# A change to a kernel

A Trainium2 kernel in raw Bass. Each change is traced through the code before it is run; then its result is given, and at the end why.

## The inputs

From the reference program:

~~~python
D_MODEL = 1024
BATCH = 1
SEQ = 1024
DEPTH = 1
DEC_BATCH = 8
DEC_SEQ = 1
PAST_LEN = 1024
PAGE_SIZE = 128
HEAD_DIM = 64
A_HEADS = 8
A_KV_HEADS = 4
A_GROUP = A_HEADS // A_KV_HEADS
D_ATTN = A_HEADS * HEAD_DIM
IDX_HEADS = 8
IDX_DIM = 64
TOPK_MAX = 256
Q_BLOCK = 128
N_BUCKETS = 32
MAX_DISTANCE = 128
H_HEADS = 8
H_KEY = 64
H_VAL = 64
D_HKEY = H_HEADS * H_KEY
D_HGRN = H_HEADS * H_VAL
HG_CHUNK = 64
D_MIX = D_ATTN + D_HGRN
EPS = 1e-6
SPLIT_WIDTHS = (D_ATTN, A_KV_HEADS * HEAD_DIM, A_KV_HEADS * HEAD_DIM, D_ATTN,
                IDX_HEADS * IDX_DIM, IDX_HEADS, IDX_DIM,
                D_HKEY, D_HKEY, D_HGRN, D_HGRN)
D_IN = sum(SPLIT_WIDTHS)
kernel_name = 'hymba_dsa_hgrn2_step'
F32 = jnp.float32
_drawn_inputs = setup_inputs
def setup_inputs(seed: int = 0) -> dict:
    key = jax.random.key(seed)
    ks = jax.random.split(key, 16)
    n_pages = PAST_LEN // PAGE_SIZE
    n_pool = (DEC_BATCH * n_pages * 5) // 4
    nrm = jax.random.normal
    page_table = jax.random.permutation(ks[0], n_pool)[:DEC_BATCH * n_pages]
    page_table = page_table.reshape(DEC_BATCH, n_pages).astype(jnp.int32)
    return {
        'x_prompt': nrm(ks[1], (BATCH, SEQ, D_MODEL), F32),
        'x_sample': nrm(ks[2], (DEC_BATCH, DEC_SEQ, D_MODEL), F32),
        'cache_k': nrm(ks[3], (DEPTH, n_pool, PAGE_SIZE, A_KV_HEADS, HEAD_DIM), F32),
        'cache_v': nrm(ks[4], (DEPTH, n_pool, PAGE_SIZE, A_KV_HEADS, HEAD_DIM), F32),
        'cache_ik': nrm(ks[5], (DEPTH, n_pool, PAGE_SIZE, IDX_DIM), F32),
        'state_hgrn': 0.5 * nrm(ks[6], (DEPTH, DEC_BATCH, H_HEADS, H_KEY, H_VAL), F32),
        'page_table': page_table,
        'rel_bias': 0.5 * nrm(ks[7], (N_BUCKETS, A_HEADS), F32),
        'ln_g': 1.0 + 0.1 * nrm(ks[8], (DEPTH, D_MODEL), F32),
        'w_in': nrm(ks[9], (DEPTH, D_MODEL, D_IN), F32) * D_MODEL ** -0.5,
        'q_norm_g': 1.0 + 0.1 * nrm(ks[10], (DEPTH, HEAD_DIM), F32),
        'k_norm_g': 1.0 + 0.1 * nrm(ks[11], (DEPTH, HEAD_DIM), F32),
        'hgrn_lb': nrm(ks[12], (DEPTH + 1, D_HKEY), F32),
        'hgrn_norm_g': 1.0 + 0.1 * nrm(ks[13], (DEPTH, H_VAL), F32),
        'w_out': nrm(ks[14], (DEPTH, D_MIX, D_MODEL), F32) * D_MIX ** -0.5,
    }
def setup_inputs(seed=0):
    import zlib
    import numpy as np
    out = dict(_drawn_inputs(seed))
    spreads = {}
    factors = {'rel_bias': 3.125, 'q_norm_g': 8.0}
    for name, (base, spread) in spreads.items():
        noise = np.random.default_rng([zlib.crc32(name.encode()), seed]).standard_normal(out[name].shape)
        drawn = base * np.exp(spread * noise) if base else spread * noise
        out[name] = __import__('jax').numpy.asarray(drawn.astype(out[name].dtype))
    for name, factor in factors.items():
        out[name] = (out[name] * factor).astype(out[name].dtype)
    return out
~~~

## The kernel

This version passes the check below. Parts that the changes do not touch are left out, as marked.

~~~python
import numpy as np
import concourse.bass as bass
from concourse import mybir
from contextlib import ExitStack
F32 = mybir.dt.float32
F32R = mybir.dt.float32r
BF16 = mybir.dt.bfloat16
F16 = mybir.dt.float16
I32 = mybir.dt.int32
ACT = mybir.ActivationFunctionType
ALU = mybir.AluOpType
AX = mybir.AxisListType
P = 128
D = 1024
KC = D // P
T = 1024
NT = T // P
SB = 8
TT = T + SB
PAST = 1024
# ... lines 21 to 23 left out
AH, KVH, IH, HH = 8, 4, 8, 8
# ... lines 25 to 31 left out
UW = 256
# ... lines 33 to 36 left out
BR = SB * AH
def rows(i):
    return P if i < NT else SB
CHUNKS = [(0, 384), (384, 384), (768, 264)]
UNITS = [("iq", 0), ("iq", 1), ("ix", 0), ("hg", 0), ("hv", 0), ("hv", 1),
         ("hg", 1), ("gh", 0), ("k", 0), ("hg", 2), ("gh", 1), ("q", 0),
         ("hg", 3), ("ga", 0), ("q", 1), ("ga", 1), ("v", 0)]
NU = len(UNITS)
NUO = D // UW
# ... lines 46 to 58 left out
JOB0 = [0]
for _u in range(NU + NUO):
    JOB0.append(JOB0[-1] + len(jobs(_u)))
PJ = 4
# ... lines 63 to 68 left out
def hymba_step(nc, x_prompt, x_sample, w_main, w_ix, cache_kt, cache_v, cache_ikt, state, pages,
# ... lines 70 to 72 left out
    with ExitStack() as ctx:
# ... lines 74 to 92 left out
        def ge(eng, s, v):
            if v > 0:
                eng.wait_ge(s, v)
        IDN = sb("ident", [P])
        ANR = sb("antidiagonal_r", [P], F32R)
# ... lines 98 to 156 left out
        SCS = sb("scores_sample", [PAST + 32])
# ... lines 158 to 168 left out
        IQS = sb("iqT_stack", [IH, T - 2 * P], F32R)
        IA = sb("ikT_high_low", [T], F32R)
        IB = sb("ikT_low_high", [T], F32R)
# ... lines 172 to 176 left out
        STG = sb("stage", [2, UW])
# ... lines 178 to 187 left out
        NQ = sb("norm_rows", [2, UW])
        SQ = sb("norm_sq", [UW])
        JA, IKN, _e = over(H0, ("square_junk", [D], F32), ("ik_rows", [NT + 1, 2, HD], F32))
        IK0 = _e
        IKT, IQP, _e = over(IK0, ("index_keys_T", [2, PAST], F32), ("iq_padded", [4, BR], F32))
        assert _e <= H0 + 8192 + 10240
        RSM, _e = over(H0, ("relu_sample", [PAST + 1], F32))
        BRAW, _e = over(XR0, ("bias_raw", [AH, NEAR], F32))
        A0 = XR0 + 33024
        QPD, KNW, PSM, PTP, PTN, VN1, OSM, SMR, _e = over(
            A0, ("q_padded", [2, SB, BR], F32), ("k_new_T", [2, SB], F32), ("prob_sample", [PAST + 8], F32),
            ("prob_T", [NPG, BR], F32), ("prob_new", [BR], F32), ("v_new", [SB, UW], F32),
            ("out_by_head", [SB, UW], F32), ("sample_rows", [768], F32))
        assert _e <= XR0 + 66048
        S0T, VBT, QHP, _e = over(H0, ("state_in", [SB, NG, HD], F32), ("v_spread", [SB, NG, HD], F32),
                                 ("hq_padded", [SB * NG, BR], F32))
# ... lines 204 to 207 left out
        SQM, XRS, YST, _e = over(_e, ("mix_sq", [512], F32), ("x_res", [2, UW], F32), ("y_rows", [2, UW], F32))
        assert _e <= R0_ + 8192, (_e, R0_)
        PSA = ctx.enter_context(nc.psum_tensor("psum", [P, 8 * 512], F32))
        def ps(bank, n=512, r=P, r0=0, o=0):
            return PSA[r0:r, bank * 512 + o:bank * 512 + o + n]
# ... lines 213 to 234 left out
        def x_rows(i):
            return x_prompt[0, i * P:(i + 1) * P, :] if i < NT else x_sample[:, 0, :]
# ... lines 237 to 243 stand in the diff
        BUILD = {0: [0, 1]}
        for t in range(1, NT):
            BUILD[AH * (t - 1) + 3] = [2 * t]
            BUILD[AH * (t - 1) + 5] = [2 * t + 1]
        def load_weights(sp, u):
            w = width(u)
            for h in range(2):
                n = 2 * u + h
                ge(sp, s["wl_done"], n - 1)
                src = w_ix[h] if u == UIX else w_main[u if u < UIX else u - 1, h]
                sp.dma_start(WR[:, h, :, 0:w], src).then_inc(s[f"w_in{h}"], 16)
        def split_w(gp, u):
            w = width(u)
            for h in range(2):
                gp.wait_ge(s[f"w_in{h}"], 16 * (u + 1))
                if u < NU:
# ... lines 260 to 263 left out
            if u < NU:
                gp.wait_ge(s["wg_done"], 2 * u + 2)
            for h in range(2):
                gp.wait_ge(s["wh_done"], 2 * u + h + 1)
                gp.tensor_tensor(WL[:, u % 2, 4 * h:4 * h + 4, 0:w], WR[:, h, :, 0:w],
# ... lines 269 to 275 stand in the diff
            for x in range(2):
                sp.wait_ge(s[f"stg_out{x}"], ALLS[x])
                sp.wait_ge(s[f"nq_out{x}"], ALLN[x])
            sp.dma_start(VT[:, :, :], v_prompt[0, 0].rearrange("(t p) h d -> p t (h d)", p=P)).then_inc(s["kv_in"], 16)
            def load_rows(i):
                ge(sp, s["b_pe"], 2 * (i - 1))
# ... lines 282 to 288 left out
            sp.wait_ge(s["out_done"], 64)
# ... lines 290 to 325 left out
            for u in (NU, NU + 1):
                load_weights(sp, u)
            def load_mix(i):
                ge(sp, s["mix_done"], i - 1)
                for dst, src in ((HOR, d_ho), (HGR, d_gh), (AGR, d_ga)):
                    sp.dma_start(dst[0:rows(i), i % 2, :], src[row0(i):row0(i) + rows(i), :])\
                        .then_inc(s[f"mix_in{i % 2}"], 16)
            sp.wait_ge(s["ks_pe"], SB)
            sp.wait_ge(s["ho_out"], 16 * NG)
            load_mix(0)
            load_mix(1)
            sp.wait_ge(s["vs_act"], 1)
# ... lines 338 to 340 left out
            sp.wait_ge(s["aos_out"], 64)
            sp.dma_start(AO[0:SB, NT, :], d_ao).then_inc(s["aos_in"], 16)
# ... lines 343 to 350 stand in the diff
                c = slice(u * UW, (u + 1) * UW)
                return a[0, i * P:(i + 1) * P, c] if i < NT else b[:, 0, c]
            def load_res(n):
                ge(sp, s["y_add"], n - 1)
                sp.dma_start(XRS[0:rows(n % (NT + 1)), n % 2, :], y_part(n, x_prompt, x_sample))\
# ... lines 356 to 362 stand in the diff
                sp.dma_start(y_part(n, y_prompt, y_sample), YST[0:rows(n % (NT + 1)), n % 2, :])\
# ... lines 364 to 369 stand in the diff
        def gp_tail(gp, link):
            gp.wait_ge(s["h0_in"], 16 * (1 + 2 * SB))
# ... lines 372 to 375 left out
            gp.tensor_tensor(S0T[:, :, :, :], S0T[:, :, :, :], VBT[:, :, :, :], ALU.add).then_inc(s["hs_gp"], 1)
            link(gp.memset(QHP[:, :, :], 0.0))
            w = SB * NG * BR
            for hh in range(2):
                link(gp.tensor_scalar(bass.AP(QHP, hh * HD * w + hh, [[w, HD], [NG * BR + 8, SB], [BR + 2, NG]]),
                                      bass.AP(QSS, hh * HD * NG * SB, [[NG * SB, HD], [1, SB], [SB, NG]]),
                                      1.0, 0.0, ALU.mult, ALU.add))
# ... lines 383 to 385 left out
            def gain(i):
                r = rows(i)
# ... lines 388 to 390 left out
            split_w(gp, NU)
            split_w(gp, NU + 1)
            for i in range(NT + 1):
                gain(i)
# ... lines 395 to 401 stand in the diff
                i = n // 2
                c = slice(i * P, (i + 1) * P)
# ... lines 404 to 413 left out
            for m in range(NA + 1):
                for n in BUILD.get(m, []):
                    build(n)
                if m < NA:
# ... lines 418 to 420 left out
                    ge(act, s["p_pe"], m - 2)
# ... lines 422 to 424 left out
                if m1 >= 0 and m1 % 2 == 0:
                    w = P * (m1 // AH + 1)
                    act.wait_ge(s["p_pe"], m1 + 1)
                    ge(act, s["v_pe"], m1 - 1)
# ... lines 429 to 433 left out
            for blk in range(2):
                act.activation(KNW[:, blk, :], ps(6, SB, o=32 + 8 * blk), ACT.Copy)
                for kv2 in range(2):
                    for g in range(2):
                        o = 512 * blk + 4 * blk + 2 * kv2 + g
                        last = act.activation(qpd[kv2 * HD:(kv2 + 1) * HD, o:512 * (blk + 1):BR + 8],
# ... lines 440 to 442 left out
            act.activation(PSM[0:BR, 0:PAST + 1], ps(0, PAST + 1, BR), ACT.Exp, scale=HD ** -0.5, bias=NB[0:BR, 0:1],
                           accum_out=RS[0:BR, 0, 0:1]).then_inc(s["ks_exp"], 1)
            act.wait_ge(s["pt_pe"], 1)
            act.activation(PTP[:, :, :], ps(4, 512).rearrange("p (g n) -> p g n", n=BR), ACT.Copy)
            act.activation(PTN[0:1, :], ps(5, BR, 1), ACT.Copy).then_inc(s["pt_act"], 1)
            act.wait_ge(s["hs_pe"], 1)
            act.activation(HOSM[0:BR, :], ps(6, HD, BR, o=256), ACT.Copy).then_inc(s["hs_act"], 1)
            act.wait_ge(s["vs_pe"], SB)
            act.activation(OSM[0:SB, :, :].rearrange("p b n -> p (b n)"), ps(0, 4 * 512, SB), ACT.Copy)\
                .then_inc(s["vs_act"], 1)
            high_w(NU)
            high_w(NU + 1)
            def mix_square(i):
                r = rows(i)
                act.wait_ge(s[f"mix_in{i % 2}"], 48 * (i // 2 + 1))
                ge(act, s["mix_sum"], i)
# ... lines 459 to 478 left out
        def dve_tail(dve, link):
# ... lines 480 to 493 left out
            for m in range(NA + 2):
# ... lines 495 to 502 left out
                if 0 <= m1 < NA and m1 % 2 == 1:
                    w = P * (m1 // AH + 1)
                    dve.wait_ge(s["p_pe"], m1 + 1)
                    ge(dve, s["v_pe"], m1 - 1)
# ... lines 507 to 518 left out
            link(dve.reduce_max(MX[0:BR, 0:1], ps(0, PAST + 1, BR), axis=AX.X))
            dve.tensor_scalar(NB[0:BR, 0:1], MX[0:BR, 0:1], -HD ** -0.5, None, ALU.mult).then_inc(s["ks_max"], 1)
            dve.wait_ge(s["ks_exp"], 1)
            link(dve.reciprocal(RI[0:BR, 0:1], RS[0:BR, 0, 0:1]))
            dve.tensor_scalar(PSM[0:BR, 0:PAST + 1], PSM[0:BR, 0:PAST + 1], RI[0:BR, 0:1], None, ALU.mult)\
                .then_inc(s["ks_norm"], 1)
            def mix_sum(i):
                r = rows(i)
# ... lines 527 to 529 left out
            def mix_rows(i):
                r, sl = rows(i), i % 2
                ge(dve, s["mt_pe"], 2 * (i - 1))
# ... lines 533 to 541 left out
            def mix_low(i):
                for h in range(2):
                    n = 2 * i + h
                    dve.wait_ge(s["mt_h"], n + 1)
                    src = ps(6 + n % 2).rearrange("p (k t) -> p k t", t=P)[:, :, 0:rows(i)]
# ... lines 547 to 552 stand in the diff
                if i < NT:
# ... lines 554 to 566 stand in the diff
                pe.wait_ge(s[f"qr_in{sl}"], 48 * (i // 2 + 1))
                ge(pe, s["b_l"], n)
                for j in range(4):
# ... lines 570 to 572 left out
            def scores(m):
# ... lines 574 to 581 left out
                ge(pe, s["s_exp"], m - 1)
                bank = 2 * (m % 2)
                q = QS[:, h, t * P:(t + 1) * P]
                for c0 in range(0, w, 512):
                    n = min(512, w - c0)
                    pe.matmul(ps(bank, n, o=c0), q, KA[:, h // 2, c0:c0 + n], start=True, stop=False)
                    for kb in (t - 1, t):
                        if kb >= 0 and c0 <= kb * P < c0 + n:
                            for half in (BH, BL):
                                pe.matmul(ps(bank, P, o=kb * P), ANR[:, :], half[:, h, (kb - t + 1) * P:(kb - t + 2) * P],
                                          start=False, stop=False)
                    if t >= 2:
                        pe.matmul(ps(bank, n, o=c0), IDB[:, :], MSK[:, 2 * SC0[t] + c0:2 * SC0[t] + c0 + n],
                                  start=False, stop=False)
                    elif c0 <= t * P < c0 + n:
                        pe.matmul(ps(bank, P, o=t * P), IDB[:, :], TRI[:, :], start=False, stop=False)
                    last = pe.matmul(ps(bank, n, o=c0), q, KB[:, h // 2, c0:c0 + n], start=False, stop=True)
# ... lines 599 to 601 left out
            def transposes(m):
                pe.wait_ge(s["s_exp"], m + 1)
                if m >= 1:
                    evacuated(m - 1)
                for b in range(m // AH + 1):
                    last = pe.transpose(ps(4, P, o=b * P), PB[:, m % 3, b * P:(b + 1) * P], IDN[:, :])
                last.then_inc(s["p_pe"], 1)
            def values(m):
                t, h = m // AH, m % AH
                evacuated(m)
                if h == 0:
                    ge(pe, s["ao_done"], t)
# ... lines 614 to 617 left out
            pe.wait_ge(s["kv_in"], 16)
            scores(0)
# ... lines 620 to 628 stand in the diff
                last = pe.transpose(ps(6, SB, o=8 * j), SMR[0:SB, j * P:(j + 1) * P], IDN[0:SB, 0:SB])
            last.then_inc(s["sm_pe"], 1)
            pe.wait_ge(s["sm_act"], 1)
            pe.wait_ge(s["masks"], 7)
            for b in range(SB):
                pe.wait_ge(s[f"kc_in{b % 2}"], 128 * (b // 2 + 1))
                for blk in range(2):
                    q = QPD[:, blk, b, :]
                    first, final = b == 0 and blk == 0, b == SB - 1 and blk == 1
                    for c in range(2):
                        pe.matmul(ps(c, 512, BR), q, KS_[:, b % 2, blk, c * 512:(c + 1) * 512], start=first, stop=final)
                    last = pe.matmul(ps(2, 1, BR), q, KNW[:, blk, b:b + 1], start=first, stop=final)
                    if first:
                        for c, w in ((0, 512), (1, 512), (2, 1)):
                            pe.matmul(ps(c, w, BR), E8B[0:8, :], MSKS[0:8, c * 512:c * 512 + w], start=False, stop=False)
                        pe.matmul(ps(1, P, BR, o=512 - P), E8H[0:8, :], UT[0:8, P - 1:2 * P - 1], start=False, stop=False)
                        pe.matmul(ps(2, 1, BR), E8H[0:8, :], UT[0:8, 2 * P - 1:2 * P], start=False, stop=False)
                last.then_inc(s["ks_pe"], 1)
            pe.wait_ge(s["ks_norm"], 1)
            for g in range(NPG):
                pe.transpose(ps(4, BR, o=g * BR), PSM[0:BR, g * P:(g + 1) * P], IDN[0:BR, 0:BR])
            pe.transpose(ps(5, BR, 1), PSM[0:BR, PAST:PAST + 1], IDN[0:BR, 0:BR]).then_inc(s["pt_pe"], 1)
            for n in range(SB * NG):
                last = pe.matmul(ps(6, HD, BR, o=256), QHP[:, n, :], S0T[:, n // NG, n % NG, :], start=n == 0,
# ... lines 653 to 655 left out
            for b in range(SB):
                pe.wait_ge(s[f"vc_in{b % 2}"], 128 * (b // 2 + 1))
                dst = ps(b // 2, UW, SB, o=b % 2 * UW)
                for g in range(NPG):
# ... lines 660 to 666 stand in the diff
                    ge(pe, s["mt_l"], n - 1)
                    for k in range(4):
# ... lines 669 to 677 stand in the diff
                             (QG[:, :], q_g), (KG[:, :], k_g), (HNG[:, :], hn_g), (PT_[0:1, :], pages),
                             (E8[0:8, :], c_e8[0]), (E8H[0:8, :], c_e8[1]), (OH[0:32, :], c_oh), (REL[0:32, :], rel),
                             (INM[:, :, :], c_masks[:, 0:256]), (BM[:, :], c_masks[:, 256:384]),
                             (HM[0:BR, :], c_masks[0:BR, 384:400]), (TRF[:, :], c_masks[:, 400:528]), (ANT[:, :], c_masks[:, 528:656])):
                sp.dma_start(dst, src).then_inc(s["const_in"], 16)
            NCONST = 17 * 16
            def load_x(g):
                for i in range(3 * g, 3 * g + 3):
                    if i >= 6:
                        ge(sp, s["xt_t"], 2 * (i - 5))
                    sp.dma_start(XB[0:rows(i), i % 6, :], x_rows(i)).then_inc(s[f"x_in{g}"], 16)
            def load_index_keys(b):
                slot = (b // 2) % 2
                if b >= 4:
                    ge(sp, s["samp_pe"], b // 2 - 1)
# ... lines 693 to 702 left out
            ge(sp, s["const_in"], NCONST)
# ... lines 704 to 707 left out
            for u in range(NU):
                kind, a = UNITS[u]
                if u + 2 < NU + NUO and u + 2 < NU:
                    load_weights(sp, u + 2)
                if u == UIX:
                    ge(sp, s["job_act"], JOB0[u + 1])
                    sp.dma_start(ik_prompt[0, 0].rearrange("(t p) d -> p t d", p=P), IKN[:, 0:NT, 0, :])\
                        .then_inc(s["out_done"], 16)
                    sp.dma_start(ik_sample[0, :, 0, :], IKN[0:SB, NT, 0, :]).then_inc(s["out_done"], 16)
                    for b in range(4, SB):
                        load_index_keys(b)
                    ge(sp, s["tab_act"], 1)
                    sp.dma_start(d_ut.ap(), UT[0:AH, :]).then_inc(s["tab_out"], 16)
                for i in range(NT + 1):
                    n = JOB0[u] + i
                    if kind in STAGED:
                        ge(sp, s["stg_act"], staged + 1)
# ... lines 725 to 728 left out
                        else:
                            dst = dst[row0(i):row0(i) + rows(i), a * UW:(a + 1) * UW]
                        sp.dma_start(dst, STG[0:rows(i), staged % 2, :]).then_inc(s[f"stg_out{staged % 2}"], 16)
                        staged += 1
                    if u in NORMED:
                        ge(sp, s["nq_done"], normed + 1)
# ... lines 735 to 737 left out
                        else:
                            dst = d_q[row0(i):row0(i) + rows(i), a * UW:(a + 1) * UW]
                        sp.dma_start(dst, NQ[0:rows(i), normed % 2, :]).then_inc(s[f"nq_out{normed % 2}"], 16)
# ... lines 741 to 751 left out
            for hh in range(2):
                sp.dma_start(s_prompt[0, 0].rearrange("(j a) k v -> a k j v", a=2)[hh],
                             ST[hh * HD:(hh + 1) * HD, :, hh * HD:(hh + 1) * HD]).then_inc(s["out_done"], 16)
            sp_tail(sp)
        @block.gpsimd
        def _(gp):
# ... lines 758 to 767 left out
            def prep(j):
                u = HGU[j]
                gp.wait_ge(s["job_act"], JOB0[u + 1])
# ... lines 771 to 776 left out
                gp.tensor_scalar(QB[:, :], QB[:, :], HD ** -0.5, 0.0, ALU.mult, ALU.add).then_inc(s["f_gp"], 1)
# ... lines 778 to 780 left out
                gp.tensor_scalar(HK[:, :], FB[:, :], -1.0, 1.0, ALU.mult, ALU.add).then_inc(s["f_gp"], 1)
                gp.tensor_scalar(KSS[:, j, :], FS[:, j, :], -1.0, 1.0, ALU.mult, ALU.add).then_inc(s["f_gp"], 1)
# ... lines 783 to 799 left out
                gp.tensor_scalar(DE[:, 0, :], b8[:, :, P - 1], 1.0, 0.0, ALU.mult, ALU.add).then_inc(s["d_gp"], 1)
# ... lines 801 to 813 left out
            def chunk(j, c):
# ... lines 815 to 822 left out
                gp.tensor_tensor(ST[:, j, :], ST[:, j, :], TMP[:, n % 2, :], ALU.add).then_inc(s["st_gp"], 1)
            def norm(r, i, gain):
# ... lines 825 to 827 left out
                gp.tensor_tensor(q, q, rep(gain[0:rows(i), :], 4), ALU.mult).then_inc(s["nq_done"], 1)
            split_w(gp, 0)
            normed = 0
            for u in range(NU):
                if u + 1 < NU:
                    split_w(gp, u + 1)
                if u == UIX:
                    for t in range(2, NT):
                        gp.wait_ge(s["sc_acc"], IH * (t - 1))
# ... lines 837 to 839 left out
                    gp.wait_ge(s["samp_sc"], 1)
                    gp.wait_ge(s["sc_pe"], IH * 6)
                    gp.wait_ge(s["tab_pe"], 1)
                    gp.wait_ge(s["out_done"], 32)
# ... lines 844 to 859 left out
        def _(act):
# ... lines 861 to 867 left out
            act.activation(ANR[:, :], ANT[:, :], ACT.Copy)
# ... lines 869 to 872 left out
            def squares(g):
                act.wait_ge(s[f"x_in{g}"], 48)
                for i in range(3 * g, 3 * g + 3):
                    r = rows(i)
                    ge(act, s["ss_done"], i)
# ... lines 878 to 884 left out
            def high_x(g):
                for i in range(3 * g, 3 * g + 3):
                    for h in range(2):
                        n = 2 * i + h
                        act.wait_ge(s["xt_t"], n + 1)
                        src = ps(6 + n % 2).rearrange("p (k t) -> p k t", t=P)[:, :, 0:rows(i)]
                        act.activation(XH[:, 4 * h:4 * h + 4, row0(i):row0(i) + rows(i)], src, ACT.Copy)\
                            .then_inc(s["xt_h"], 1)
# ... lines 893 to 901 stand in the diff
                    else:
                        act.wait_ge(s[f"w_in{h}"], 16 * (u + 1))
# ... lines 904 to 916 left out
            def chunk_a(j, c):
                n = NT * j + c
                act.wait_ge(s["a_pe"], n + 1)
                ge(act, s["o_pe"], n - 1)
# ... lines 921 to 925 left out
            def chunk_b(j, c):
                n = NT * j + c
                act.wait_ge(s["u_pe"], n + 1)
                ge(act, s["st_gp"], n - 1)
# ... lines 930 to 932 left out
                if c == 0:
                    ge(act, s["ho_out"], 16 * j)
# ... lines 935 to 944 left out
            def evac(u, q):
                kind, a = UNITS[u]
                form, i, c = jobs(u)[q]
                n = JOB0[u] + q
                act.wait_ge(s["job_pe"], n + 1)
                bank = n % PJ
                r = rows(i) if form == "N" else P
                if kind == "iq":
# ... lines 953 to 956 left out
                    act.activation(IQS[0:HD, 2 * j, dst], ps(bank, hi - lo, HD, o=lo), ACT.Copy)
                    last = act.activation(IQS[HD:P, 2 * j + 1, dst], ps(bank, hi - lo, P, HD, lo), ACT.Copy)
                    if c == 2:
                        act.wait_ge(s["init_gp"], 1)
                        iqp = IQP[:, :, :].rearrange("p a b -> p (a b)")
                        for hh in range(2):
                            for b2 in range(2):
                                last = act.activation(
                                    iqp[b2 * HD:(b2 + 1) * HD, 8 * b2 + 2 * j + hh:4 * BR:BR + 16],
# ... lines 966 to 978 left out
                elif kind == "hv":
                    last = act.activation(HV[0:r, i, a * UW:(a + 1) * UW], ps(bank, UW, r), ACT.Copy)
                elif kind in STAGED:
                    g = staged[0]
                    ge(act, s[f"stg_out{g % 2}"], 16 * (g // 2))
                    act.activation(STG[0:r, g % 2, :], ps(bank, UW, r),
# ... lines 985 to 988 left out
                else:
                    g = normed[0]
                    ge(act, s[f"nq_out{g % 2}"], 16 * (g // 2))
                    act.activation(NQ[0:r, g % 2, :], ps(bank, UW, r), ACT.Copy)
# ... lines 993 to 1012 left out
            for u in range(NU):
                if u + 1 < NU:
# ... lines 1015 to 1027 left out
                if u == UIX:
                    for g in range(2):
                        act.wait_ge(s["ik_t"], g + 1)
                        c = slice(512 * g, 512 * g + 512)
                        act.activation(IA[0:HD, c], ps(6 + g, 512, HD), ACT.Copy)
                        act.activation(IB[HD:P, c], ps(6 + g, 512, P, HD), ACT.Copy).then_inc(s["ik_h"], 1)
# ... lines 1034 to 1046 stand in the diff
            chain = [0]
            def link(ins):
                chain[0] += 1
# ... lines 1050 to 1062 left out
            dve.tensor_scalar(OML[:, :], LB[:, :], -1.0, 1.0, ALU.mult, ALU.add).then_inc(s["lb_done"], 1)
            def x_norm(g):
                c = slice(3 * g, 3 * g + 3)
                dve.wait_ge(s["ss_done"], 3 * g + 3)
                dve.tensor_scalar(STAT[:, 1, c], STAT[:, 0, c], 1.0 / D, EPS, ALU.mult, ALU.add)\
# ... lines 1068 to 1071 left out
                link(dve.tensor_scalar(STAT[:, 3, c], STAT[:, 3, c], -0.5, 1.5, ALU.mult, ALU.add))
                link(dve.tensor_tensor(STAT[:, 3, c], STAT[:, 3, c], STAT[:, 2, c], ALU.mult))
                for i in range(3 * g, 3 * g + 3):
                    r = rows(i)
                    dve.tensor_scalar(XB[0:r, i % 6, :], XB[0:r, i % 6, :], STAT[0:r, 3, i:i + 1], None, ALU.mult)\
                        .then_inc(s["xn_done"], 1)
            def low_x(g):
                for i in range(3 * g, 3 * g + 3):
                    for h in range(2):
                        n = 2 * i + h
                        dve.wait_ge(s["xt_h"], n + 1)
                        src = ps(6 + n % 2).rearrange("p (k t) -> p k t", t=P)[:, :, 0:rows(i)]
                        c = slice(row0(i), row0(i) + rows(i))
# ... lines 1085 to 1092 left out
            for u in range(UIX):
                for q, (form, i, c) in enumerate(jobs(u)):
                    n = JOB0[u] + q
# ... lines 1096 to 1100 left out
                    dve.tensor_tensor(IQS[HD:P, 2 * j, dst], ps(n % PJ, hi - lo, HD, o=lo), f(IQS[0:HD, 2 * j, dst]),
                                      ALU.subtract)
                    dve.tensor_tensor(IQS[0:HD, 2 * j + 1, dst], ps(n % PJ, hi - lo, P, HD, lo),
                                      f(IQS[HD:P, 2 * j + 1, dst]), ALU.subtract).then_inc(s["iq_low"], 1)
            for g in range(2):
                c = slice(512 * g, 512 * g + 512)
                dve.wait_ge(s["ik_h"], g + 1)
                dve.tensor_tensor(IB[0:HD, c], ps(6 + g, 512, HD), f(IA[0:HD, c]), ALU.subtract)
                dve.tensor_tensor(IA[HD:P, c], ps(6 + g, 512, P, HD), f(IB[HD:P, c]), ALU.subtract)\
                    .then_inc(s["ik_l"], 1)
            dve.wait_ge(s["iw_pe"], 1)
# ... lines 1112 to 1119 stand in the diff
                sc = SC[:, SC0[t]:SC0[t] + w]
                dve.wait_ge(s["sc_relu"], m + 1)
                if h == 0:
                    ins = dve.tensor_scalar(sc, RB[:, m % 2, 0:w], IW[:, t, h:h + 1], None, ALU.mult)
                else:
# ... lines 1125 to 1130 stand in the diff
            tiles.append((6, SB, SCS[0:SB, 0:PAST + 1], PAST + 1))
            def count(threshold, op, done):
                for k, r, sc, w in tiles:
                    dve.tensor_scalar(JK[0:r, 0:w], sc, threshold(k, r), None, op, ALU.add,
# ... lines 1135 to 1153 left out
            def scan(j):
                dve.wait_ge(s["f_ln"], j + 1)
                dve.tensor_tensor_scan(FB[:, :], RM[:, :], FB[:, :], 0.0, ALU.mult, ALU.add)\
                    .then_inc(s["scan_done"], 1)
            def masks():
# ... lines 1159 to 1161 left out
                link(dve.tensor_scalar(NEED[:, :], CNT[:, :], -1.0, float(TOPK), ALU.mult, ALU.add))
                for k, r, sc, w in tiles:
                    thr = CAND[0:r, k:k + 1].bitcast(F32)
                    link(dve.tensor_scalar(JK[0:r, 0:w], sc, thr, None, ALU.is_equal))
                    link(dve.tensor_tensor_scan(CU[0:r, 0:w], JK[0:r, 0:w], JK[0:r, 0:w], 0.0, ALU.add, ALU.max))
                    link(dve.scalar_tensor_tensor(CU[0:r, 0:w], CU[0:r, 0:w], NEED[0:r, k:k + 1], JK[0:r, 0:w],
                                                  ALU.is_le, ALU.mult))
                    link(dve.scalar_tensor_tensor(JK[0:r, 0:w], sc, thr, CU[0:r, 0:w], ALU.is_gt, ALU.add))
                    m = MSK[:, 2 * SC0[k + 2]:2 * SC0[k + 2] + w] if k < 6 else MSKS[0:SB, 0:w]
                    dve.tensor_scalar(m, JK[0:r, 0:w], -1.0, -NEG, ALU.add, ALU.mult).then_inc(s["masks"], 1)
# ... lines 1172 to 1183 left out
        def _(pe):
            pe.wait_ge(s["const_in"], NCONST_)
            pe.matmul(ps(6, UL, AH), REL[0:32, :], OH[0:32, :], start=True, stop=True).then_inc(s["tab_pe"], 1)
            def transpose_x(i):
                pe.wait_ge(s["xn_done"], i + 1)
                for h in range(2):
                    n = 2 * i + h
                    ge(pe, s["xt_l"], n - 1)
                    if n == 0:
                        pe.wait_ge(s["tab_act"], 1)
                    for k in range(4):
                        last = pe.transpose(ps(6 + n % 2, rows(i), o=k * P), XB[0:rows(i), i % 6, (4 * h + k) * P:(4 * h + k + 1) * P],
                                            IDN[0:rows(i), 0:rows(i)])
                    last.then_inc(s["xt_t"], 1)
            def chunk_a(j, c):
# ... lines 1199 to 1201 left out
                ge(pe, s["at_act"], n - 1)
# ... lines 1203 to 1211 left out
            def chunk_b(j, c):
                n = NT * j + c
                pe.wait_ge(s["at_act"], n + 1)
                ge(pe, s["u_act"], n)
                v = HV[:, c, j * P:(j + 1) * P]
                pe.matmul(ps(5, P), KTN[:, n % 2, :], v, start=True, stop=True).then_inc(s["u_pe"], 1)
                ge(pe, s["st_gp"], n)
                ge(pe, s["o_act"], n)
# ... lines 1220 to 1222 left out
                pe.wait_ge(s["at_gp"], n + 1)
                for hh in range(2):
# ... lines 1225 to 1237 stand in the diff
                        pe.wait_ge(s["job_act"], m + 1)
                        if m < JOB0[UIX]:
                            pe.wait_ge(s["iq_low"], m + 1)
                    if u == 0:
                        pe.wait_ge(s["xt_l"], 6 * (c + 1))
                    if u >= NU:
                        pe.wait_ge(s["mt_l"], 2 * (i + 1))
                    for k in range(KC):
                        for x, ww in ((XH, WH), (XL, WH), (XH, WL)):
                            first, final = k == 0 and x is XH and ww is WH, k == KC - 1 and ww is WL
                            if form == "T":
                                t0, cw = CHUNKS[c]
                                last = pe.matmul(ps(n % PJ, cw), ww[:, sl, k, i * P:(i + 1) * P], x[:, k, t0:t0 + cw],
                                                 start=first, stop=final)
                            else:
                                last = pe.matmul(ps(n % PJ, w, rows(i)), x[:, k, row0(i):row0(i) + rows(i)],
                                                 ww[:, sl, k, 0:w], start=first, stop=final)
                    last.then_inc(s["job_pe"], 1)
                    if u in HUNIT and 1 <= q:
                        chunk_a(HUNIT[u], q - 1)
                        if q >= 2:
# ... lines 1259 to 1266 stand in the diff
            for u in range(UIX + 1):
                unit(u)
            pe.wait_ge(s["job_act"], JOB0[UIX + 1])
            for g, (lo, hi) in enumerate(((0, 4), (4, 8), (8, 9))):
                if g == 2:
                    pe.wait_ge(s["ik_l"], 1)
                for i in range(lo, hi):
                    last = pe.transpose(ps(6 + g % 2, rows(i), o=(i - lo) * P), IKN[0:rows(i), i, :, :].rearrange("p a d -> p (a d)"),
                                        IDN[0:rows(i), 0:rows(i)])
# ... lines 1276 to 1281 stand in the diff
                pe.wait_ge(s[f"ikc_in{sl}"], 256 * (bp // 2 + 1))
                for c in range(2):
                    pe.matmul(ps(c, 512, BR), IQP[:, bp, :], IKT[:, sl, c * 512:(c + 1) * 512], start=bp == 0, stop=bp == 3)
                pe.matmul(ps(2, 1, BR), IQP[:, bp, :], IKNEW[:, bp:bp + 1], start=bp == 0, stop=bp == 3)\
                    .then_inc(s["samp_pe"], 1)
            pe.wait_ge(s["samp_relu"], 1)
            pe.wait_ge(s["iw_sel"], 1)
            for c, w in ((0, 512), (1, 512), (2, 1)):
# ... lines 1290 to 1305 stand in the diff
_OUTS = [(1, T, D), (SB, 1, D), (1, 1, T, KVH, HD), (1, 1, T, KVH, HD), (1, 1, T, HD), (1, 1, HH, HD, HD),
         (1, SB, 1, KVH, HD), (1, SB, 1, KVH, HD), (1, SB, 1, HD), (1, SB, HH, HD, HD)]
def _columns():
# ... lines 1309 to 1311 left out
    for kind, a in UNITS:
# ... lines 1313 to 1316 left out
        else:
            out.append([(part[kind] + a * UW, UW)])
# ... lines 1319 to 1325 left out
def _constants():
# ... lines 1327 to 1331 left out
    e8 = np.zeros((2, 8, BR), np.float32)
# ... lines 1333 to 1347 left out
def kernel(**inputs):
# ... lines 1349 to 1356 left out
    main = [unit_layout(w) for u, w in enumerate(parts) if u != UIX]
    main += [unit_layout(w_out[:, c * UW:(c + 1) * UW]) for c in range(NUO)]
    data = {
        "x_prompt": x["x_prompt"], "x_sample": x["x_sample"],
        "w_main": np.stack(main), "w_ix": unit_layout(parts[UIX]),
        "cache_kt": x["cache_k"][0].reshape(-1, P, 2, P).transpose(0, 3, 2, 1),
        "cache_v": x["cache_v"][0].reshape(-1, P, UW),
# ... lines 1364 to 1384 left out
~~~

## The check

Each version is built for the chip and then run in the instruction-level simulator with its race detector on. The run must end, and the outputs must be finite and agree with the reference within bounds. A version can fail by a data race, a semaphore race, a deadlock, NaN or inf, wrong values, a read of memory that it has not written, or a refusal by the build. The simulator fills memory that was never written with NaN and refuses most reads of bytes that still belong to an earlier tile.

## Change 1, to the kernel above

~~~diff
--- before.py
+++ after.py
@@ -237,7 +237,6 @@
         OH, REL, _ = over(ST_OFF, ("bucket_of_distance", [UL], F32), ("rel_bias", [AH], F32))
         def row0(i):
             return min(i, NT) * P
-        JUNKB = 7
         ALLS = [sum(1 for g in range((NT + 1) * len(STG_UNITS)) if g % 2 == x) * 16 for x in range(2)]
         ALLN = [sum(1 for g in range((NT + 1) * len(NORMED)) if g % 2 == x) * 16 for x in range(2)]
         NA = NT * AH
@@ -269,7 +268,7 @@
                                  f(WH[:, u % 2, 4 * h:4 * h + 4, 0:w]), ALU.subtract)\
                     .then_inc(s["wl_done"], 1)
         def sp_tail(sp):
-            sp.wait_ge(s["unit_pe"], NU)
+            sp.wait_ge(s["job_pe"], JOB0[NU])
             sp.wait_ge(s["tab_out"], 16)
             sp.dma_start(BRAW[:, :, :], bass.AP(d_ut, 0, [[1, P], [UL, AH], [1, NEAR]]))\
                 .then_inc(s["braw_in"], 16)
@@ -343,8 +342,6 @@
             sp.wait_ge(s["hs_act"], 1)
             sp.dma_start(d_ho[T:TT, :].rearrange("b (h v) -> (b h) v", v=HD), HOSM[0:BR, :]).then_inc(s["ho_out"], 16)
             sp.wait_ge(s["ho_out"], 16 * (NG + 1))
-            for i in range(2, NT + 1):
-                load_mix(i)
             NY = NUO * (NT + 1)
             def y_part(n, a, b):
                 u, i = n // (NT + 1), n % (NT + 1)
@@ -356,7 +353,7 @@
                     .then_inc(s[f"xr_in{n % 2}"], 16)
             load_res(0)
             load_res(1)
-            for n in range(NY):
+            def store_y(n):
                 if n % (NT + 1) == 4 and n // (NT + 1) + 2 < NUO:
                     load_weights(sp, NU + n // (NT + 1) + 2)
                 sp.wait_ge(s["y_add"], n + 1)
@@ -364,6 +361,12 @@
                     .then_inc(s[f"y_out{n % 2}"], 16)
                 if n + 2 < NY:
                     load_res(n + 2)
+            for i in range(2, NT + 1):
+                load_mix(i)
+                if i >= 3:
+                    store_y(i - 3)
+            for n in range(NT - 2, NY):
+                store_y(n)
             sp.wait_ge(s["y_out0"], NY * 8)
             sp.wait_ge(s["y_out1"], NY * 8)
             sp.wait_ge(s["hso_out"], 16 * 2 * SB)
@@ -395,7 +398,7 @@
             split_w(gp, NU + 2)
             split_w(gp, NU + 3)
         def act_tail(act, link, high_w):
-            act.wait_ge(s["unit_pe"], NU)
+            act.wait_ge(s["job_pe"], JOB0[NU])
             act.wait_ge(s["braw_in"], 16)
             act.activation(BH[:, :, :], BRAW[:, :, :], ACT.Copy).then_inc(s["br_h"], 1)
             def build(n):
@@ -547,6 +550,13 @@
                     c = slice(row0(i), row0(i) + rows(i))
                     dve.tensor_tensor(XL[:, 4 * h:4 * h + 4, c], src, f(XH[:, 4 * h:4 * h + 4, c]), ALU.subtract)\
                         .then_inc(s["mt_l"], 1)
+            def add_residual(n):
+                r = rows(n % (NT + 1))
+                dve.wait_ge(s["job_pe"], JOB0[NU] + n + 1)
+                dve.wait_ge(s[f"xr_in{n % 2}"], 16 * (n // 2 + 1))
+                ge(dve, s[f"y_out{n % 2}"], 16 * (n // 2))
+                dve.tensor_tensor(YST[0:r, n % 2, :], ps((JOB0[NU] + n) % PJ, UW, r), XRS[0:r, n % 2, :], ALU.add)\
+                    .then_inc(s["y_add"], 1)
             mix_sum(0)
             mix_rows(0)
             for i in range(NT + 1):
@@ -554,13 +564,10 @@
                     mix_sum(i + 1)
                     mix_rows(i + 1)
                 mix_low(i)
-            for n in range(NUO * (NT + 1)):
-                r = rows(n % (NT + 1))
-                dve.wait_ge(s["job_pe"], JOB0[NU] + n + 1)
-                dve.wait_ge(s[f"xr_in{n % 2}"], 16 * (n // 2 + 1))
-                ge(dve, s[f"y_out{n % 2}"], 16 * (n // 2))
-                dve.tensor_tensor(YST[0:r, n % 2, :], ps((JOB0[NU] + n) % PJ, UW, r), XRS[0:r, n % 2, :], ALU.add)\
-                    .then_inc(s["y_add"], 1)
+                if i >= 1:
+                    add_residual(i - 1)
+            for n in range(NT, NUO * (NT + 1)):
+                add_residual(n)
         def pe_tail(pe, unit):
             def build(n):
                 i, sl = n // 2, (n // 2) % 2
@@ -620,9 +627,9 @@
             for m in range(NA):
                 if m + 1 < NA:
                     scores(m + 1)
-                transposes(m)
                 if m >= 1:
                     values(m - 1)
+                transposes(m)
             values(NA - 1)
             pe.wait_ge(s["sm_in"], 48)
             for j in range(6):
@@ -660,7 +667,8 @@
                     pe.matmul(dst, PTP[:, g, 8 * b:8 * b + 8], VS_[:, b % 2, g, :], start=g == 0, stop=False)
                 pe.matmul(dst, PTN[0:1, 8 * b:8 * b + 8], VN1[0:1, b, :], start=False, stop=True).then_inc(s["vs_pe"], 1)
             pe.wait_ge(s["hs_act"], 1)
-            for i in range(NT + 1):
+            pe.wait_ge(s["vs_act"], 1)
+            def transpose_mix(i):
                 pe.wait_ge(s["mix_done"], i + 1)
                 for h in range(2):
                     n = 2 * i + h
@@ -669,9 +677,9 @@
                         last = pe.transpose(ps(6 + n % 2, rows(i), o=k * P), MIX[0:rows(i), i % 2, (4 * h + k) * P:(4 * h + k + 1) * P],
                                             IDN[0:rows(i), 0:rows(i)])
                     last.then_inc(s["mt_pe"], 1)
-            pe.wait_ge(s["vs_act"], 1)
+            transpose_mix(0)
             for u in range(NU, NU + NUO):
-                unit(u)
+                unit(u, transpose_mix)
         @block.sync
         def _(sp):
             for dst, src in ((IDN[:, :], c_ident), (LNG[:, :], ln_g), (LBR[:, :, :], lbs), (BITF[:, :], c_bits),
@@ -893,9 +901,9 @@
             def high_w(u):
                 w = width(u)
                 if NU > u >= 2:
-                    act.wait_ge(s["unit_pe"], u - 1)
+                    act.wait_ge(s["job_pe"], JOB0[u - 1])
                 if u > NU + 1:
-                    act.wait_ge(s["unit_pe"], u - 1)
+                    act.wait_ge(s["job_pe"], JOB0[u - 1])
                 for h in range(2):
                     if u < NU:
                         act.wait_ge(s["wg_done"], 2 * u + h + 1)
@@ -1034,13 +1042,14 @@
                     act.wait_ge(s["ik_t"], 3)
                     act.activation(IKNEW[0:HD, :], ps(6, SB, HD)[:, 0:SB:2], ACT.Copy)
                     act.activation(IKNEW[HD:P, :], ps(6, SB, P, HD)[:, 1:SB:2], ACT.Copy).then_inc(s["ik_h"], 1)
-                    act.wait_ge(s["samp_pe"], 4)
-                    act.activation(RSM[0:BR, :], ps(0, PAST + 1, BR), ACT.Relu).then_inc(s["samp_relu"], 1)
                     for m in range(IH * 6):
                         w = P * (m // IH + 3)
                         act.wait_ge(s["sc_pe"], m + 1)
                         ge(act, s["sc_acc"], m - 1)
                         act.activation(RB[:, m % 2, 0:w], ps(2 * (m % 3), w), ACT.Relu).then_inc(s["sc_relu"], 1)
+                    act.wait_ge(s["out_done"], 32)
+                    act.wait_ge(s["samp_pe"], 4)
+                    act.activation(RSM[0:BR, :], ps(0, PAST + 1, BR), ACT.Relu).then_inc(s["samp_relu"], 1)
             act_tail(act, link, high_w)
         @block.vector
         def _(dve):
@@ -1112,8 +1121,6 @@
             link(dve.tensor_tensor(HMT[0:BR, :], ps(7, IH, BR), HM[0:BR, 0:8], ALU.mult))
             link(dve.reduce_sum(IWC[0:BR, :], HMT[0:BR, :], axis=AX.X))
             dve.tensor_scalar(WSEL[0:BR, :], HM[0:BR, 8:16], IWC[0:BR, 0:1], None, ALU.mult).then_inc(s["iw_sel"], 1)
-            dve.wait_ge(s["samp_w"], 1)
-            dve.tensor_copy(SCS[0:SB, 0:PAST + 1], ps(3, PAST + 1, SB)).then_inc(s["samp_sc"], 1)
             for m in range(IH * 6):
                 t, h = m // IH + 2, m % IH
                 w = P * (t + 1)
@@ -1125,6 +1132,8 @@
                     dve.wait_ge(s["sc_acc"], m)
                     ins = dve.scalar_tensor_tensor(sc, RB[:, m % 2, 0:w], IW[:, t, h:h + 1], sc, ALU.mult, ALU.add)
                 ins.then_inc(s["sc_acc"], 1)
+            dve.wait_ge(s["samp_w"], 1)
+            dve.tensor_copy(SCS[0:SB, 0:PAST + 1], ps(3, PAST + 1, SB)).then_inc(s["samp_sc"], 1)
             dve.wait_ge(s["sc_seen"], 6)
             dve.wait_ge(s["samp_sc"], 1)
             tiles = [(t - 2, P, SC[:, SC0[t]:SC0[t] + P * (t + 1)], P * (t + 1)) for t in range(2, NT)]
@@ -1225,13 +1234,15 @@
                     last = pe.matmul(ps(4, HD, o=hh * HD), ATB[:, n % 2, hh, :], v[:, hh * HD:(hh + 1) * HD],
                                      start=False, stop=hh == 1)
                 last.then_inc(s["o_pe"], 1)
-            def unit(u):
+            def unit(u, transpose_mix=None):
                 w = width(u)
                 sl = u % 2
                 pe.wait_ge(s["wl_done"], 2 * u + 2)
                 for q, (form, i, c) in enumerate(jobs(u)):
                     n = JOB0[u] + q
                     m = n - PJ
+                    if u == NU and q < NT:
+                        transpose_mix(q + 1)
                     if m >= JOB0[NU]:
                         pe.wait_ge(s["y_add"], m - JOB0[NU] + 1)
                     elif m >= 0:
@@ -1259,8 +1270,6 @@
                             chunk_b(HUNIT[u], q - 2)
                 if u in HUNIT:
                     chunk_b(HUNIT[u], NT - 1)
-                pe.wait_ge(s["job_pe"], JOB0[u + 1])
-                pe.matmul(ps(JUNKB, 2, 2), ANR[:, 0:2], ANR[:, 0:2], start=True, stop=True).then_inc(s["unit_pe"], 1)
             for i in range(NT + 1):
                 transpose_x(i)
             pe.wait_ge(s["init_act"], 1)
@@ -1276,6 +1285,16 @@
                 last.then_inc(s["ik_t"], 1)
             pe.wait_ge(s["ik_l"], 2)
             pe.matmul(ps(7, IH, BR), E8[0:8, :], IW[0:8, NT, :], start=True, stop=True).then_inc(s["iw_pe"], 1)
+            for m in range(IH * 6):
+                t, h = m // IH + 2, m % IH
+                ge(pe, s["sc_relu"], m - 2)
+                for c0 in range(0, P * (t + 1), 512):
+                    w = min(512, P * (t + 1) - c0)
+                    for kk, stack in enumerate((IA, IB)):
+                        last = pe.matmul(ps(2 * (m % 3) + c0 // 512, w), IQS[:, h, (t - 2) * P:(t - 1) * P],
+                                         stack[:, c0:c0 + w], start=kk == 0, stop=kk == 1)
+                last.then_inc(s["sc_pe"], 1)
+            pe.wait_ge(s["sc_relu"], IH * 6)
             pe.wait_ge(s["ik_h"], 3)
             for bp in range(4):
                 sl = bp % 2
@@ -1290,16 +1309,6 @@
                 last = pe.matmul(ps(3 + c, w, SB), WSEL[0:BR, :], RSM[0:BR, c * 512:c * 512 + w], start=True, stop=True)
             last.then_inc(s["samp_w"], 1)
             pe.wait_ge(s["samp_sc"], 1)
-            for m in range(IH * 6):
-                t, h = m // IH + 2, m % IH
-                ge(pe, s["sc_relu"], m - 2)
-                for c0 in range(0, P * (t + 1), 512):
-                    w = min(512, P * (t + 1) - c0)
-                    for kk, stack in enumerate((IA, IB)):
-                        last = pe.matmul(ps(2 * (m % 3) + c0 // 512, w), IQS[:, h, (t - 2) * P:(t - 1) * P],
-                                         stack[:, c0:c0 + w], start=kk == 0, stop=kk == 1)
-                last.then_inc(s["sc_pe"], 1)
-            pe.wait_ge(s["sc_relu"], IH * 6)
             for u in range(UIX + 1, NU):
                 unit(u)
             pe_tail(pe, unit)
~~~

### Trace

1. Hunks in order.
- `JUNKB` is removed.
- `sp_tail`: `unit_pe >= NU` becomes `job_pe >= JOB0[NU]`, ahead of the BRAW, VT and row loads.
- SP: `load_mix(2..8)` moves after `load_res(0/1)` and interleaves with `store_y`; touches XRS, YST, `mix_in`, `xr_in`, `y_out`.
- `act_tail`: the same wait swap, ahead of BH.
- DVE: `add_residual` moves into the mix loop; touches YST and banks 0-3.
- PE attention: `values(m-1)` goes before `transposes(m)`; banks 4-5 and 7, `p_pe`, `v_pe`.
- PE: `transpose_mix` becomes a function called from `unit(NU)`; banks 6-7. The `vs_act` wait moves earlier.
- `high_w`: `unit_pe` becomes `job_pe`.
- ACT, DVE, PE at UIX: sample scores move after the 48 prompt scores, with a new `out_done` wait; banks 0-5, RSM, SCS.
- `unit`: the self-wait and junk matmul are removed.

2. Is `job_pe >= JOB0[u-1]` as strong as `unit_pe >= u-1` for `high_w`? The old value was met after units 0..u-2. JOB0[u-1] is the job count of units 0..u-2, and each job's last matmul does `last.then_inc(s["job_pe"], 1)`. WH slot u%2 was last read by unit u-2, whose reads are all job matmuls. For u=3, JOB0[2]=12 covers both iq units. The Trainium skill says MATMULs start and complete in program order, so the increment covers earlier ones. The write of WL follows through `wh_done`. Equal for weights.

3. At the tail, `unit_pe >= NU` also covered a trailing `chunk_b` of the last unit. `job_pe >= JOB0[NU]` covers every PE instruction before the last "v" job. BRAW lies at XR0; the sum 66048 = 2*33024 matches two [KC, TT] fp32 buffers, and jobs are the readers of the x operands. The chunks escape only if the "v" unit is in HUNIT. HUNIT's definition is left out; the last "hg" unit has index 12, with three nine-job units between it and "v" at 16. The printed lines show no fault; this remains a small unknown.

4. Does the removed self-wait protect a bank? Job n writes bank n%4 after `job_act` or `y_add` for job n-4, and evacuation waits for `job_pe`. Bank 7 only loses a writer. No printed wait on `unit_pe` is left; lines left out cannot be searched.

5. UIX reorder, PE. Before the loop, PE has waited `job_act >= JOB0[3]`, `ik_l >= 2` and, in unit 2, `iq_low` for m up to 16, so all 12 iq jobs are read out of banks 0-3 and IQS, IA, IB are complete. m=0 writes banks 0-1, m=1 banks 2-3, m=2 banks 4-5; m=3 waits `sc_relu >= 1`. After m=47, `pe.wait_ge(s["sc_relu"], IH * 6)` frees banks 0-5. The sample then writes 0-2, waits `samp_relu`, writes 3-5, and `samp_sc` holds the next unit. Bank 6 (IKNEW) and bank 7 (HMT) lie outside the loop; `ik_h >= 3` and `iw_sel` are still waited on before later use. No collision.

6. Can the engines lock there? ACT: 48 relus, then `out_done >= 32`, then `samp_pe >= 4`. DVE: 48 accumulations, then `samp_w`. GpSimd: `sc_acc` first, then `samp_sc`. All place the sample last. SP issues both ik output DMAs before `load_index_keys(4)` blocks on `samp_pe >= 1`, so `out_done` reaches 32 independently. The next weights are not needed until after `samp_sc`. The order has no cycle.

7. RSM takes 1025*4 = 4100 bytes from H0; JA takes 4096, so RSM covers the first four bytes of IKN, which the ik_prompt DMA reads. The new wait for 32 covers both DMAs. The other two `out_done` increments are the state stores at the end of the unit loop, and the GpSimd wait for `out_done >= 32` follows `samp_sc`, so 32 can come only from these two. RSM is safe. IKT now lives longer beside RB and SC; their allocations are left out, so an alias cannot be tested. GpSimd's later waits still include `samp_sc`, `sc_pe` and `out_done`.

8. Attention swap. m=0: scores(1), transposes(0). m=1: scores(2), values(0), transposes(1). values(0) waits for `evacuated(0)`, which needs `p_pe >= 1`, already issued. Middle m: evacuation m-1 needs `p_pe >= m` from the previous trip and `v_pe >= m-2`, values up to m-3. Exp(m+1), should it precede that evacuation on ACT, needs scores(m+1), issued first, and `p_pe >= m-1`. `transposes(m)` already waited for `evacuated(m-1)`, so the wait is only earlier.

9. Could `ao_done` close a cycle, since transposes(8t+1) now follows values(8t), which waits `ao_done >= t`? That needs the previous tile's last value, 8t-1, issued on trip 8t, whose evacuation needs transposes(8t-1). A consumer lagging two steps behind needs scores(8t+1), already issued, and transposes(8t) at most. Lines 507-518 are left out, but the loop length `NA + 2` fits that lag. The last `values(NA - 1)` still follows the loop. No cycle shows.

10. Mix interleave. PE: T(0), T(1), job 0, T(2), job 1, ... T(8), job 7, job 8. DVE step i: rows(i+1), low(i), residual(i-1). Trip i=1: residual 0 needs job 0, which needs T(1) issued and `mt_l >= 2`, from low(0). T(1) needs `mix_done >= 2`, from rows(1) at step 0. Middle: job 4 needs `y_add >= 1`, done at DVE step 1; T(5) needs rows(5), at step 4, whose residual needs only job 3. Last: residual 7 at step 8 needs job 7 after T(8); rows(8) came at step 7. Residuals 8..35 follow. Every residual index occurs once.

11. SP against that. i=3: load_mix(3), then store 0 needing `y_add >= 1`, DVE step 1, which needs mix tile 2, already loaded. General: store i-3 needs DVE step i-2, which needs tile i-1, loaded. Residual 2 at step 3 needs `xr_in0 >= 32` and `y_out0 >= 16`, both from store 0 at i=3; load_mix(3) needs only `mix_done >= 2`. Store 4 at i=7 loads weights NU+2, waiting up to `wl_done >= 2*NU+4`, which GpSimd reaches before its gains. i=8 does store 5; the remainder starts at NT-2 = 6. No gap, no repeat.

12. Are XRS and YST overwritten while live? They follow SQM in one `over` call, so they are disjoint from it. The XRS load now comes before later mix tiles, but after `vs_act`, `hs_act` and `ho_out`. `vs_act` follows all attention work on PE and ACT, and DVE through `ks_norm`; `hs_act` covers the QHP and S0T matmuls. S0T output was never awaited by the earlier mix loads either. XRS slot reuse waits for `y_add`, YST reuse for `y_out`.

13. PSUM there: transposes use banks 6-7, gated by `hs_act` and `mt_l`; jobs use 0-3, freed by the earlier `vs_act` and then by `y_add`. ACT and DVE reads of 6-7 precede `mt_l`. No same-bank overlap. Operands are the former ones, so legality is unchanged.

14. Weighing: no printed line fails. The riskiest new access is RSM beside the IKN store, closed by `act.wait_ge(s["out_done"], 32)`. Left over are unseen aliases (RB and SC with IKT) and HUNIT. The forecast is a pass.

Verdict before the run: it passes the check (chance of passing: 82 in 100).

### Result

The version passed the check.

## Why change 1 passed

A near version deadlocked:

~~~text
DeadlockException: Deadlock detected!
simulate(): machine quiescent with 10 timeline(s) still parked — deadlock:
  Core 0: DVE waits for ACT, ACT waits for PE, PE waits for DVE.
  The program has branches, so an instruction said to be still to come may never run.
  Core 0: DVE is stuck at I-7331 (TensorTensor, kernel.py:547): mt_h (Sem209) is 12 and must be >= 13. ACT I-6131 (Activation, kernel.py:469) would add 1, but ACT is stuck at it; 5 more instructions would add to it.
[cut]
~~~

From that version to this one:

~~~diff
--- before.py
+++ after.py
@@ -343,6 +343,4 @@
             sp.dma_start(d_ho[T:TT, :].rearrange("b (h v) -> (b h) v", v=HD), HOSM[0:BR, :]).then_inc(s["ho_out"], 16)
             sp.wait_ge(s["ho_out"], 16 * (NG + 1))
-            for i in range(2, NT + 1):
-                load_mix(i)
             NY = NUO * (NT + 1)
             def y_part(n, a, b):
@@ -356,5 +354,5 @@
             load_res(0)
             load_res(1)
-            for n in range(NY):
+            def store_y(n):
                 if n % (NT + 1) == 4 and n // (NT + 1) + 2 < NUO:
                     load_weights(sp, NU + n // (NT + 1) + 2)
@@ -364,4 +362,10 @@
                 if n + 2 < NY:
                     load_res(n + 2)
+            for i in range(2, NT + 1):
+                load_mix(i)
+                if i >= 3:
+                    store_y(i - 3)
+            for n in range(NT - 2, NY):
+                store_y(n)
             sp.wait_ge(s["y_out0"], NY * 8)
             sp.wait_ge(s["y_out1"], NY * 8)
@@ -547,4 +551,11 @@
                     dve.tensor_tensor(XL[:, 4 * h:4 * h + 4, c], src, f(XH[:, 4 * h:4 * h + 4, c]), ALU.subtract)\
                         .then_inc(s["mt_l"], 1)
+            def add_residual(n):
+                r = rows(n % (NT + 1))
+                dve.wait_ge(s["job_pe"], JOB0[NU] + n + 1)
+                dve.wait_ge(s[f"xr_in{n % 2}"], 16 * (n // 2 + 1))
+                ge(dve, s[f"y_out{n % 2}"], 16 * (n // 2))
+                dve.tensor_tensor(YST[0:r, n % 2, :], ps((JOB0[NU] + n) % PJ, UW, r), XRS[0:r, n % 2, :], ALU.add)\
+                    .then_inc(s["y_add"], 1)
             mix_sum(0)
             mix_rows(0)
@@ -554,11 +565,8 @@
                     mix_rows(i + 1)
                 mix_low(i)
-            for n in range(NUO * (NT + 1)):
-                r = rows(n % (NT + 1))
-                dve.wait_ge(s["job_pe"], JOB0[NU] + n + 1)
-                dve.wait_ge(s[f"xr_in{n % 2}"], 16 * (n // 2 + 1))
-                ge(dve, s[f"y_out{n % 2}"], 16 * (n // 2))
-                dve.tensor_tensor(YST[0:r, n % 2, :], ps((JOB0[NU] + n) % PJ, UW, r), XRS[0:r, n % 2, :], ALU.add)\
-                    .then_inc(s["y_add"], 1)
+                if i >= 1:
+                    add_residual(i - 1)
+            for n in range(NT, NUO * (NT + 1)):
+                add_residual(n)
         def pe_tail(pe, unit):
             def build(n):
~~~

The riskiest place is PE's mix transposes interleaved with unit(NU). Under `if u == NU and q < NT: transpose_mix(q + 1)`, PE issues tile 5's transposes at q = 4. It then waits at job 4 for `y_add` to reach 4 - PJ + 1 = 1, before tile 6's transposes.

In the near version DVE ran `mix_low` for all nine tiles before any residual add. It stopped at n = 12, tile 6, needing `mt_h` >= 13. Tiles 0 to 5 give exactly the 12 in the message, and 12 + 1 + 5 = 18 = 2 * 9. ACT lacked tile 6's transposes, and PE lacked the `y_add` that only the later DVE loop gave. That is the printed cycle, DVE to ACT to PE to DVE. PE's job-4 wait is read from the code, as the printed part of the message does not show it.

Here `if i >= 1: add_residual(i - 1)` supplies that first increment at DVE step 1. SP must follow: residual 2, at step 3, needs `xr_in0` >= 32, which comes from `load_res(2)` inside `store_y(0)`, now issued right after `load_mix(3)`. Interleaving DVE alone would likely stall already at residual 0 (not run). The rule is from the code: on in-order streams, the increment for a bank's reuse must precede whatever depends on the blocked instruction.

On a chip. No chip run of this version is shown, and a pass in the simulator leaves that open.

The trace in hindsight. The forecast was right. Steps 10 and 11 decided it, pairing job 4's `y_add >= 1` with DVE step 1 and store 0 with i = 3.

Step 5 has two false statements. "m=0 writes banks 0-1, m=1 banks 2-3, m=2 banks 4-5": at t = 2 the width is 384, so each writes one bank: 0, 2 and 4. "`iq_low` for m up to 16": `if m < JOB0[UIX]` stops at m = 11, taking step 2's 12 iq jobs. Neither changes the finding.

Steps 2, 3, 7, 9, 10 and 11 lean on left-out lines: `jobs`, HUNIT, buffer placement, the attention evacuation and `mix_done`'s producer. The pass settles the HUNIT and IKT doubts for the simulated run only.

To carry over. When one engine's stage is interleaved with a later stage that waits for freed PSUM banks, check that the freeing engine, and the DMA queue feeding it, interleave too, by tracing the first job that reuses a bank.
